# A change to a kernel

A Trainium2 kernel in Tile for eight cores. Each change is traced through the code before it is run; then its result is given, and at the end why.

## The inputs

From the reference program:

~~~python
D_MODEL = 1024
BATCH = 1
SEQ = 1024
DEPTH = 1
DEC_BATCH = 1
DEC_SEQ = 256
PAST_LEN = 128
GRID_W = 64
GDN_HEADS = 4
GDN_DK = 128
GDN_DV = 128
CONV_K = 5
CHUNK = 64
ATT_HEADS = 4
ATT_KV_HEADS = 2
ATT_HD = 128
ATT_GROUP = ATT_HEADS // ATT_KV_HEADS
Q_BLOCK = 128
ROPE_THETA = 10000.0
D_FF = 4 * D_MODEL
EPS = 1e-6
GDN_QK = GDN_HEADS * GDN_DK
GDN_VW = GDN_HEADS * GDN_DV
GDN_CONV_W = 2 * GDN_QK + GDN_VW
ATT_Q = ATT_HEADS * ATT_HD
ATT_KV = ATT_KV_HEADS * ATT_HD
MIX_WIDTH = GDN_VW + ATT_Q
IN_SIZES = (GDN_CONV_W, GDN_VW, GDN_HEADS, GDN_HEADS, GDN_HEADS, GDN_HEADS, ATT_Q, ATT_KV, ATT_KV)
IN_WIDTH = sum(IN_SIZES)
kernel_name = "hybrid_bidir_gdn_axial_gqa_encoder"
_drawn_inputs = setup_float32
def setup_float32(seed: int = 0) -> dict:
    key = jax.random.key(0)
    ks = jax.random.split(key, 20)
    f32 = jnp.float32
    def gain(k, shape):
        return 1.0 + 0.1 * jax.random.normal(k, shape, f32)
    dt = jnp.exp(jax.random.uniform(ks[6], (DEPTH, 2, GDN_HEADS), f32, math.log(0.001), math.log(0.1)))
    dt_bias = dt + jnp.log(-jnp.expm1(-dt))
    A_log = jnp.log(jax.random.uniform(ks[7], (DEPTH, 2, GDN_HEADS), f32, 1.0, 16.0))
    return {
        "x_prompt": jax.random.normal(ks[0], (BATCH, SEQ, D_MODEL), f32),
        "x_sample": jax.random.normal(ks[1], (DEC_BATCH, DEC_SEQ, D_MODEL), f32),
        "norm_mix_pre": gain(ks[2], (DEPTH, D_MODEL)),
        "w_in": jax.random.normal(ks[3], (DEPTH, D_MODEL, IN_WIDTH), f32) * D_MODEL ** -0.5,
        "conv_w": jax.random.normal(ks[4], (DEPTH, CONV_K, GDN_CONV_W), f32) * CONV_K ** -0.5,
        "A_log_f": A_log[:, 0],
        "A_log_b": A_log[:, 1],
        "dt_bias_f": dt_bias[:, 0],
        "dt_bias_b": dt_bias[:, 1],
        "gdn_norm_w": gain(ks[8], (DEPTH, GDN_DV)),
        "q_norm_w": gain(ks[9], (DEPTH, ATT_HD)),
        "k_norm_w": gain(ks[10], (DEPTH, ATT_HD)),
        "w_out": jax.random.normal(ks[11], (DEPTH, MIX_WIDTH, D_MODEL), f32) * MIX_WIDTH ** -0.5,
        "norm_mix_post": gain(ks[12], (DEPTH, D_MODEL)),
        "norm_mlp_pre": gain(ks[13], (DEPTH, D_MODEL)),
        "w_up": jax.random.normal(ks[14], (DEPTH, D_MODEL, D_FF), f32) * D_MODEL ** -0.5,
        "w_down": jax.random.normal(ks[15], (DEPTH, D_FF, D_MODEL), f32) * D_FF ** -0.5,
        "norm_mlp_post": gain(ks[16], (DEPTH, D_MODEL)),
    }
def setup_float32(seed=0):
    import zlib
    import numpy as np
    out = dict(_drawn_inputs(seed))
    spreads = {}
    factors = {'q_norm_w': 3.855, 'k_norm_w': 3.766}
    for name, (base, spread) in spreads.items():
        noise = np.random.default_rng([zlib.crc32(name.encode()), seed]).standard_normal(out[name].shape)
        drawn = base * np.exp(spread * noise) if base else spread * noise
        out[name] = __import__('jax').numpy.asarray(drawn.astype(out[name].dtype))
    for name, factor in factors.items():
        out[name] = (out[name] * factor).astype(out[name].dtype)
    return out
def setup_inputs():
    return {k: jnp.asarray(v).astype(jnp.bfloat16) for k, v in setup_float32(0).items()}
~~~

## The kernel

This version passes the check below. Parts that the changes do not touch are left out, as marked.

~~~python
import numpy as np
import ml_dtypes
from contextlib import ExitStack
from concourse import mybir, bass
import concourse.tile as tile
from concourse.libnrt import PhysicalAddress, get_dma_mask_from_physical, logical_to_physical_core_id
BF = mybir.dt.bfloat16
F32 = mybir.dt.float32
U16 = mybir.dt.uint16
AF = mybir.ActivationFunctionType
# ... lines 11 to 17 stand in the diff
    tgt = arm.logical - arm.logical % 8 + r
    phys = logical_to_physical_core_id(tgt, arm.node_id_4)
    pa = PhysicalAddress.from_phys(phys, node_id=arm.node_id_4)
    return dict(pid=pa.pnc, routing_id=pa.rid, dma_engine_mask=get_dma_mask_from_physical(arm.pa.phys, phys))
def incs_from(arm, r):
    src = logical_to_physical_core_id(arm.logical - arm.logical % 8 + r, arm.node_id_4)
    return bin(get_dma_mask_from_physical(src, arm.pa.phys)).count("1")
def make_tables():
    bf = ml_dtypes.bfloat16
    p = np.arange(128)
    ident = np.eye(128)
    negf = np.where(p[None, :] >= p[:, None], 0.0, -1e30)
    negr = np.where(p[None, :] <= p[:, None], 0.0, -1e30)
    uf = (p[:, None] <= p[None, :]).astype(np.float32)
    ur = (p[:, None] >= p[None, :]).astype(np.float32)
    cb = np.concatenate([ident, negf, negr, np.ones((128, 128)), uf, ur], 1).astype(bf)
    cf = np.concatenate([uf, ur, np.ones((128, 128), np.float32)], 1).astype(np.float32)
    pd = np.zeros((2, 128, 308), np.float32)
    for d in range(2):
        for j in range(128):
            pd[d, 127 - j if d else j, j] = 1
            n = 32 * (3 - j // 32) + j % 32
            pd[d, 127 - n if d else j, 128 + j] = 1
        for j in range(4):
            pd[d, (j ^ 1) if d else j, 256 + j] = 1
        for c in range(47):
# ... lines 44 to 46 left out
            pd[d, r, 260 + c] = 1
    pd = pd.astype(bf)
    msk = np.zeros((128, 2, 7, 64), np.uint16)
    for ty in range(2):
        for l in range(7):
            s = 1 << l
            cols = [c for c in range(128) if (c // s) % 2 == ty]
            for ci, c in enumerate(cols):
                for r in range(128):
# ... lines 56 to 62 stand in the diff
            tt = (1024 if i < 4 else 256) - 1 - n if d else n
            row = (tt // 64).astype(np.float32)[:, None] * inv[None, :]
# ... lines 65 to 72 stand in the diff
        for o, blk in enumerate([d, 2 + d, 1 - d, 3 - d]):
# ... lines 74 to 80 stand in the diff
        self.off, self.made = {}, {}
    def want(self, name, shape, dtype, p0, p1):
        n = int(np.prod(shape[1:])) * (4 if dtype == F32 else 2)
        self.spec.append((name, shape, dtype, p0, p1, (n + 31) // 32 * 32))
    def plan(self):
        placed = []
        for s in sorted(self.spec, key=lambda s: (-s[5], s[3])):
            busy = sorted((o, o + q[5]) for o, q in placed if not (q[4] < s[3] or s[4] < q[3]))
            at = 0
            for a, b in busy:
                if at + s[5] <= a:
                    break
                at = max(at, b)
            assert at + s[5] <= self.limit, (s[0], at, s[5])
            placed.append((at, s))
            self.off[s[0]] = at
        self.top = max(o + s[5] for o, s in placed)
        self.by = {s[0]: s for s in self.spec}
    def get(self, name):
        if name not in self.made:
            _, shape, dtype, _, _, _ = self.by[name]
            self.made[name] = self.pool.tile(list(shape), dtype, name=name, offset=self.off[name])
        return self.made[name]
def kernel(tc, ins, outs):
# ... lines 105 to 112 left out
    V, S, T, G = nc.vector, nc.scalar, nc.tensor, nc.gpsimd
    SYNC = mybir.DependencyInfo(mybir.DependencyClass.Sync, mybir.DependencyReason.DATA)
    NOSYNC = mybir.DependencyInfo(mybir.DependencyClass.NoSync, mybir.DependencyReason.DATA)
    def after(a, b, info=SYNC):
        tc.add_manual_dep(a.ins, b.ins.name, info, reason="order")
    with ExitStack() as ctx:
        ctx.enter_context(nc.allow_non_contiguous_dma(reason="column slices"))
        RP = ctx.enter_context(tc.sbuf_pool(name="rot", bufs=2))
        AP_ = ctx.enter_context(tc.sbuf_pool(name="arena", bufs=1))
        PF = ctx.enter_context(tc.psum_pool(name="pf", bufs=2))
        PR = ctx.enter_context(tc.psum_pool(name="pr", bufs=2))
        PA = ctx.enter_context(tc.psum_pool(name="pa", bufs=2))
        PB = ctx.enter_context(tc.psum_pool(name="pb", bufs=1))
        turn = [0]
        def ps(ty=None):
            if ty is None:
                ty = turn[0] = 1 - turn[0]
            if ty == 0:
                return PF.tile([128, 512], F32, name="psf", tag="psf")
            return PR.tile([128, 512], F32, name="psr", tag="psr")
        def pa():
            return PA.tile([128, 512], F32, name="psa", tag="psa")
        A = Arena(AP_, 196000)
        W = A.want
        for n in range(3):
            W(f"wu{n}", [128, 8, 1024], BF, 0, 5 if n < 1 else 6)
        W("wu3", [128, 8, 1024], BF, 4, 6)
        W("wo", [128, 8, 1024], BF, 2, 4)
        W("wd0", [128, 8, 1024], BF, 2, 7)
# ... lines 142 to 148 left out
        W("kv", [128, 2, 2, 640], BF, 0, 3)
# ... lines 150 to 154 left out
        W("osnd", [128, 5, 128], BF, 3, 4)
        W("orcv", [128, 5, 128], BF, 0, 4)
        W("cb", [128, 768], BF, 0, 8)
# ... lines 158 to 187 stand in the diff
                W(f"M{l}_{ty}", [128, 5, 128], BF, 0, 3)
            W(f"Xi_{ty}", [128, 5, 128], BF, 0, 3)
            W(f"VK_{ty}", [128, 5, 256], BF, 2, 3)
# ... lines 191 to 195 left out
            W(f"mt_{ty}", [128, 5, 128], BF, 3, 3)
            W(f"qp_{ty}", [128, 5, 128], BF, 3, 3)
        W("junk", [128, 1024], BF, 0, 0)
# ... lines 199 to 207 stand in the diff
            W(n, [128, 8, 160], BF, 4, 5 if n == "mixw" else 7)
        W("hm", [128, 8, 160], BF, 4, 6)
        W("act", [128, 32, 160], BF, 5, 7)
        W("x1t0", [112, 1024], BF, 5, 8)
# ... lines 212 to 218 stand in the diff
            W(n, [128, w], F32, a, b)
        for ty in range(2):
            W(f"gh_{ty}", [128, 10], BF, 2, 3)
# ... lines 222 to 228 stand in the diff
        kvh = nc.s_assert_within(pid >> 2, 0, 1, skip_runtime_bounds_check_because="pid is below 8")
        dd = pid & 1
        cat = [g_("cat0"), g_("cat1")]
        snd = [g_("snd0"), g_("snd1")]
        land, kv, X0, X1 = g_("land"), g_("kv"), g_("X0"), g_("X1")
        G0, Gp, G1, orcv = g_("G0"), g_("Gp"), g_("G1"), g_("orcv")
        x5 = [land[:, 1024 * i:1024 * i + 1024] for i in range(5)]
        hT = land[:, 5120:5120 + 5184].rearrange("p (k t) -> p k t", k=8)
# ... lines 237 to 242 left out
        pl0 = S.preload_act_table_set("silu_and_others")
        with tc.collective(replica_groups=[list(range(8))],
                           shared_outs=[cat[0][:], cat[1][:], land[:], kv[:], X1[:], G1[:], orcv[:]],
                           sems=7) as cc:
            s_att, s_gdn, s_o, s_c1, s_c0, s_f0, s_f1 = cc.sems
            cb, cf, pd, msk = g_("cb"), g_("cf"), g_("pd"), g_("msk")
            ident = cb[:, 0:128]
            neg = [cb[:, 128:256], cb[:, 256:384]]
            ones_b = cb[:, 384:512]
            ub = [cb[:, 512:640], cb[:, 640:768]]
            uu = [cf[:, 0:128], cf[:, 128:256]]
            ones_f = cf[:, 256:384]
            pdir = pd[:, 0:128]
            pdb = pd[:, 128:256]
            mskv = msk[:].bitcast(U16).rearrange("p (a l s) -> p a l s", a=2, l=7)
            sp = ins["x_prompt"][0]
            ss = ins["x_sample"][0]
            dma = nc.sync.dma_start
            wv = g_("wv")
            xh = g_("xh")
            for i in range(4):
                dma(out=x5[i], in_=sp[bass.ds(dd * (896 - 256 * i) + 128 * i, 128), :])
                if i == 0:
                    dma(out=pd[:], in_=d_pd[bass.ds(dd, 1)].squeeze(0))
                    dma(out=wv[0:15, :], in_=ins["conv_w"][0].rearrange("j (g x) -> (j g) x", g=3)[:, bass.ds(hh * 128, 128)])
            dma(out=x5[4], in_=ss[bass.ds(dd * 128, 128), :])
            dma(out=xh[0:2, :], in_=sp[bass.ds(512 - dd * 2, 2), :])
            dma(out=xh[2:4, :], in_=ss[bass.ds(128 - dd * 2, 2), :])
            for j, n in ((3, "norm_mix_pre"), (0, "norm_mix_post"), (1, "norm_mlp_pre"), (2, "norm_mlp_post")):
# ... lines 272 to 278 stand in the diff
            for j, n in enumerate(["A_log_f", "A_log_b", "dt_bias_f", "dt_bias_b"]):
                dma(out=aux[:, 4 * j:4 * j + 4], in_=ins[n][0:1, :].partition_broadcast(128))
            dma(out=wz[:, :, 0:128], in_=wi[:, :, bass.ds(hh * 128 + 1536, 128)])
# ... lines 282 to 290 stand in the diff
            dma(out=msk[:].bitcast(U16), in_=d_msk[:])
            xa, xb = g_("xa"), g_("xb")
            dma(out=xa[:], in_=sp[bass.ds(dd * 512 + hh * 128, 128), :])
            dma(out=xb[:], in_=ss[bass.ds(dd * 128 + hh * 32, 32), :])
# ... lines 295 to 298 left out
            for n in range(2):
                for q in range(2):
                    dma(out=wu[n][:, :, 512 * q:512 * q + 512], in_=wuv[:, :, 1024 * n + 512 * q:1024 * n + 512 * q + 512])
            wcol, diag = g_("wcol"), g_("diag")
            pw = pa()
            pwb = pw[:].bitcast(BF)
            T.transpose(pwb[:, 0:47], wv[:], pd[0:47, 260:307])
            V.tensor_copy(wcol[:], pwb[:, 0:47])
            nwb = wcol[:, 39:47].unsqueeze(2)
# ... lines 308 to 311 left out
            def stat(i):
                s_, n = stage(i)
                if i in (2, 5):
                    junk = g_("junkv")
                    V.scalar_tensor_tensor(junk[0:n, :], s_, 1.0 / 1024, s_, op0=ALU.mult, op1=ALU.mult, accum_out=sst[0:n, i:i + 1])
                else:
                    junk = g_("junk")
# ... lines 319 to 322 left out
            def diag_r(i):
                s_, n = stage(i)
                dr = drs[i] = RP.tile([128, 128], BF, name="dr", tag="dr", bufs=3)
                if i < 5:
                    V.tensor_scalar(dr[:], pdir, rst[:, i:i + 1], None, op0=ALU.mult)
                    pts[i] = []
                    for hf in range(2):
                        pt = ps()
# ... lines 331 to 333 left out
                else:
                    V.tensor_scalar(dr[0:4, 0:4], pd[0:4, 256:260], rst[0:4, i:i + 1], None, op0=ALU.mult)
                    pt = pts[i] = pa()
                    for k in range(8):
                        T.matmul(pt[:, 4 * k:4 * k + 4], lhsT=s_[:, 128 * k:128 * k + 128], rhs=dr[0:4, 0:4], start=True, stop=True)
            def evac(i, hf):
                if i == 5:
                    pv = pts[5][:, 0:32].rearrange("p (k t) -> p k t", k=8)
# ... lines 342 to 344 left out
                pt = pts[i][hf]
# ... lines 346 to 385 left out
            G.tensor_tensor(at3, aux[:].unsqueeze(1).to_broadcast([128, 4, 16]), oh[:, 1], op=ALU.mult)
            V.tensor_reduce(aux4[:], at3, axis=AX.X, op=ALU.add)
            after(V.tensor_tensor(diag[:], ident.unsqueeze(1).to_broadcast([128, 15, 128]),
                                  wcol[:, 0:15].unsqueeze(2).to_broadcast([128, 15, 128]), op=ALU.mult), ev, NOSYNC)
            zs, gates = g_("zs"), g_("gates")
            silus = []
            def base(i):
                return 2 + 128 * i if i < 4 else 518
            for i in range(5):
                pp = pa()
                for k in range(8):
                    T.matmul(pp[:, 0:128], lhsT=hT[:, k, base(i):base(i) + 128], rhs=wz[:, k, :], start=(k == 0), stop=(k == 7))
                silus.append(S.activation(zs[:, i, :], pp[:, 0:128], AF.Silu))
            pT = g_("pT")
            for half in range(2):
                for g in range(3):
                    pp = ps()
                    for k in range(8):
# ... lines 404 to 409 stand in the diff
                    T.matmul(pg_[:, 4 * i:4 * i + 4], lhsT=hT[:, k, base(i):base(i) + 128], rhs=gw[:, k, :], start=(k == 0), stop=(k == 7))
            V.tensor_copy(gates[:], pg_[:, 0:20])
            for i in range(5):
# ... lines 413 to 418 left out
                silus.append(S.activation(X0[:, i, :], pc[:, 0:384], AF.Silu))
            pl1 = S.preload_act_table_set("natural_log_exp_and_others")
# ... lines 421 to 423 left out
            def act(out, in_, func, **kw):
                a = S.activation(out, in_, func, **kw)
                after(a, pl1, NOSYNC)
                return a
# ... lines 428 to 433 stand in the diff
            eb, beta, u, na, gg, ea = v52("eb"), v52("beta"), v52("u"), v52("na"), v52("gg"), g_("ea")
            act(eb, gv[:, :, :, 0], AF.Exp, scale=-1.0)
            V.tensor_scalar(eb, eb, 1.0, None, op0=ALU.add)
            V.reciprocal(beta, eb)
            av = aux4[:].rearrange("p (d c) -> p d c", d=2)
            V.tensor_tensor(u, gv[:, :, :, 1], av[:, :, 1].unsqueeze(1).to_broadcast([128, 5, 2]), op=ALU.add)
            V.scalar_tensor_tensor(na, u, -1.0, u, op0=ALU.mult, op1=ALU.min)
            act(na, na, AF.Exp)
            act(na, na, AF.Ln, bias=1.0)
            V.scalar_tensor_tensor(u, u, 0.0, na, op0=ALU.max, op1=ALU.add)
            act(ea[:], av[:, :, 0], AF.Exp)
            V.scalar_tensor_tensor(gg, u, -1.0, ea[:].unsqueeze(1).to_broadcast([128, 5, 2]), op0=ALU.mult, op1=ALU.mult)
            for dst, o in ((G0, 0), (Gp, 1)):
                V.tensor_copy(dst[:, 0, :], beta[:, :, o])
                V.tensor_copy(dst[:, 1, :], gg[:, :, o])
            sq = g_("sq")
            sl = g_("sl")[:].rearrange("p (a b) -> p a b", a=5)
            for i in range(5):
                V.tensor_tensor(sq[:, i], X0[:, i, 0:256], X0[:, i, 0:256], op=ALU.mult)
                V.tensor_reduce(sl[:, i, :], sq[:, i].rearrange("p (b c) -> p b c", b=2), axis=AX.X, op=ALU.add)
# ... lines 454 to 462 left out
            for arm in tc.SwitchCoreId([mybir.EngineType.Pool]):
                me = arm.logical % 8
                cc.remote_dma(X1[:], X0[:], remote_sem=s_gdn, **peer_of(arm, me ^ 1))
                cc.remote_dma(G1[:], Gp[:], remote_sem=s_gdn, **peer_of(arm, me ^ 1))
                cc.wait_inc(s_gdn, 2 * incs_from(arm, me ^ 1), acquire=[X1[:], G1[:]])
# ... lines 468 to 470 left out
            def gdn_pre(ty):
                X, Gt = XS[ty], GS[ty]
                n = f"_{ty}"
                pg = ps(ty)
# ... lines 475 to 477 left out
                V.tensor_tensor(gq[:], Gt[:, 1, :], gh[:, 0, :], op=ALU.subtract)
                V.tensor_copy(gh[:, 1, :], gq[:])
                V.tensor_tensor(gq[:], gh[:, 0, :], gh[:, 1, :], op=ALU.add)
                T.matmul(pg[:, 0:5], lhsT=uu[ty], rhs=gq[:], start=True, stop=True)
                T.matmul(pg[:, 5:10], lhsT=ones_f, rhs=gq[:], start=True, stop=True)
# ... lines 483 to 489 stand in the diff
                act(ex[:, 2, :], dl[:], AF.Exp)
                V.tensor_scalar(nb[:, 0, :], Gt[:, 0, :], -1.0, None, op0=ALU.mult)
                V.tensor_tensor(nb[:, 1, :], nb[:, 0, :], ex[:, 0, :], op=ALU.mult)
                VK, KB, ke, qd, AQ = g_("VK" + n), g_("KB" + n), g_("ke" + n), g_("qd" + n), g_("AQ" + n)
# ... lines 494 to 500 stand in the diff
                        T.matmul(pe[:, 0:128], lhsT=gh[:, a, c:c + 1].to_broadcast([128, 128]), rhs=ub[ty], start=(a == 0), stop=False)
                    T.matmul(pe[:, 0:128], lhsT=ident, rhs=neg[ty], start=False, stop=True)
                    ET = RP.tile([128, 128], BF, name="ET", tag="ET", bufs=3)
                    act(ET[:], pe[:, 0:128], AF.Exp, bias=ngc[:, c:c + 1])
                    ptb = pe[:, 128:320].bitcast(BF)
                    T.transpose(ptb[:, 0:128], k_[:, c], ident)
                    T.transpose(ptb[:, 128:256], KB[:, c, :], ident)
                    T.transpose(ptb[:, 256:384], q_[:, c], ident)
                    TT = RP.tile([128, 384], BF, name="TT", tag="TT", bufs=3)
                    if c % 2:
                        S.copy(TT[:], ptb[:, 0:384])
                    else:
                        V.tensor_copy(TT[:], ptb[:, 0:384])
                    pq = ps(ty)
                    T.matmul(pq[:, 0:256], lhsT=TT[:, 0:128], rhs=TT[:, 128:384], start=True, stop=True)
# ... lines 516 to 522 stand in the diff
                ex = EX[ty]
                q_, k_, v_ = X[:, :, 0:128], X[:, :, 128:256], X[:, :, 256:384]
                def bc(a):
                    return a.unsqueeze(2).to_broadcast([128, 5, 128])
                G.tensor_tensor(VKs[ty][:, :, 0:128], v_, bc(Gt[:, 0, :]), op=ALU.mult)
                G.tensor_tensor(VKs[ty][:, :, 128:256], k_, bc(nb[:, 1, :]), op=ALU.mult)
                G.tensor_tensor(KE[ty][:], k_, bc(ex[:, 2, :]), op=ALU.mult)
                G.tensor_tensor(QD[ty][:], q_, bc(ex[:, 0, :]), op=ALU.mult)
            def inv_level(ty, l):
                s = 1 << l
                e, lt = ty, 1 - ty
                AQ, Xi, Ti, M = QK[ty], g_(f"Xi_{ty}"), g_(f"M0_{ty}"), g_(f"M{l}_{ty}")
                def cols(ap, w):
                    return ap.rearrange("p (n two s) -> p n two s", two=2, s=s)[:, :, w, :]
                def colsc(t, w):
                    return t[:].rearrange("p c (n two s) -> p (c n) two s", two=2, s=s)[:, :, w, :]
                pm = ps(ty)
                for c in range(5):
                    s_ = ident if l == 0 else Ti[:, c, :]
                    T.matmul(pm[:, 64 * c:64 * c + 64], lhsT=AQ[:, c, 0, :], rhs=cols(s_, e), start=True, stop=True)
                V.copy_predicated(colsc(M, e).rearrange("p (c n) s -> p c n s", c=5),
                                  mskv[:, ty, l, :].rearrange("p (n s) -> p n s", s=s).unsqueeze(1).to_broadcast([128, 5, 64 // s, s]),
                                  pm[:, 0:320].rearrange("p (c n s) -> p c n s", c=5, s=s))
                if 0 < l < 6:
                    pq = ps(ty)
                    for c in range(5):
                        T.matmul(pq[:, 64 * c:64 * c + 64], lhsT=Xi[:, c, :], rhs=cols(M[:, c, :], e), start=True, stop=True)
                    S.copy(colsc(Ti, e), pq[:, 0:320].rearrange("p (n s) -> p n s", s=s))
                px = ps(ty)
                for c in range(5):
                    T.matmul(px[:, 64 * c:64 * c + 64], lhsT=M[:, c, :], rhs=cols(Xi[:, c, :], lt), start=True, stop=True)
                S.copy(colsc(Xi, lt), px[:, 0:320].rearrange("p (n s) -> p n s", s=s))
            def gdn_post(ty):
                n = f"_{ty}"
                uw, mt, qp, Xi = g_("uw" + n), g_("mt" + n), g_("qp" + n), g_("Xi" + n)
                AQ, ke, qd, ex = QK[ty], KE[ty], QD[ty], EX[ty]
                for c in (range(5) if ty == 0 else (3, 2, 1, 4, 0)):
                    pu = ps(ty)
                    T.matmul(pu[:, 0:256], lhsT=Xi[:, c, :], rhs=VKs[ty][:, c, :], start=True, stop=True)
                    S.copy(uw[:, c, :], pu[:, 0:256])
                    pz = ps(ty)
                    T.matmul(pz[:, 0:128], lhsT=qd[:, c, :], rhs=ident, start=True, stop=False)
                    T.matmul(pz[:, 0:128], lhsT=uw[:, c, 128:256], rhs=AQ[:, c, 1, :], start=False, stop=True)
                    T.matmul(pz[:, 128:256], lhsT=uw[:, c, 128:256], rhs=ke[:, c, :], start=True, stop=True)
                    S.copy(qp[:, c, :], pz[:, 0:128])
                    V.scalar_tensor_tensor(mt[:, c, :], ident, ex[:, 1, c:c + 1], pz[:, 128:256], op0=ALU.mult, op1=ALU.add)
                UW[ty], MT[ty], QP[ty] = uw, mt, qp
            oown, osnd = g_("oown"), g_("osnd")
            def scan(seq, first):
                S_prev = None
                for ty, c in seq:
                    S_new = None
                    if (ty, c) != seq[-1]:
# ... lines 576 to 579 left out
                        S_new = RP.tile([128, 128], BF, name=f"S{first}", tag=f"S{first}", bufs=3)
                        V.tensor_copy(S_new[:], pn[:, 0:128])
                    po = ps(0)
                    T.matmul(po[:, 0:128], lhsT=QK[ty][:, c, 1, :], rhs=UW[ty][:, c, 0:128], start=True, stop=S_prev is None)
                    if S_prev is not None:
# ... lines 585 to 640 stand in the diff
            for q in range(2):
# ... lines 642 to 650 stand in the diff
                pb = PB.tile([128, 1024], F32, name="pb", tag="pb")
                if i < 4:
                    nk = 8
                    T.matmul(pb[:, 0:512], lhsT=qT[:, i, :], rhs=kv[:, 0, 0, 0:512], start=True, stop=True)
                    T.matmul(pb[:, 512:1024], lhsT=qT[:, i, :], rhs=kv[:, 1, 0, 0:512], start=True, stop=True)
                    vs = [kv[:, a, 1, 128 * t:128 * t + 128] for a in range(2) for t in range(4)]
                else:
                    nk = 2
                    T.matmul(pb[:, 0:128], lhsT=qT[:, i, :], rhs=kv[:, 0, 0, 512:640], start=True, stop=True)
                    T.matmul(pb[:, 128:256], lhsT=qT[:, i, :], rhs=kv[:, 1, 0, 512:640], start=True, stop=True)
                    vs = [kv[:, a, 1, 512:640] for a in range(2)]
# ... lines 662 to 671 stand in the diff
                    T.transpose(ptb[:, 128 * k:128 * k + 128], pr[:, 128 * k:128 * k + 128], ident)
                prT = RP.tile([128, 1024], BF, name="prT", tag="prT", bufs=1)
                V.tensor_copy(prT[:, 0:nn], ptb[:, 0:nn])
                po = pa()
                for k in range(nk):
                    T.matmul(po[:, 0:128], lhsT=prT[:, 128 * k:128 * k + 128], rhs=vs[k], start=(k == 0), stop=(k == nk - 1))
                V.reciprocal(sm[:], sm[:])
                oo = RP.tile([128, 128], BF, name="oo", tag="oo")
                V.tensor_scalar(oo[:], po[:, 0:128], sm[:], None, op0=ALU.mult)
                pf = pa()
# ... lines 682 to 689 left out
            def cat_exchange(kind, sem):
                for arm in tc.SwitchCoreId([mybir.EngineType.Pool]):
                    me = arm.logical % 8
                    d, h = me & 1, me >> 1
                    tot = 0
                    for k in range(1, 4):
                        t = (h + k) % 4
                        cc.remote_dma(cat[kind][:, h, :], snd[kind][:, slot(t, d), :], remote_sem=sem, **peer_of(arm, 2 * t + d))
                        tot += incs_from(arm, 2 * t + d)
                    G.tensor_copy(cat[kind][:, h, :], snd[kind][:, slot(h, d), :])
# ... lines 700 to 721 stand in the diff
                cc.wait_inc(s_o, incs_from(arm, me ^ 1), acquire=[orcv[:]])
            cat_exchange(1, s_c1)
            so, og = g_("so"), g_("og")
            V.tensor_tensor(oown[:], oown[:], orcv[:], op=ALU.add)
            for i in range(5):
                jk = RP.tile([128, 128], BF, name="junks", tag="junks")
                S.activation(jk[:], oown[:, i, :], AF.Square, accum_out=so[:, i:i + 1])
            rsqrt_act(so[:], so[:], 1.0 / 128)
            pt = pa()
            ptb = pt[:].bitcast(BF)
            for i in range(5):
                V.scalar_tensor_tensor(og[:, i, :], oown[:, i, :], so[:, i:i + 1], zs[:, i, :], op0=ALU.mult, op1=ALU.mult)
                ogt = T.transpose(ptb[:, 128 * i:128 * i + 128], og[:, i, :], pdir if i < 4 else pdb)
            V.tensor_copy(snd[0][:, :, 0:128], ptb[:, 0:512].rearrange("p (a b) -> p a b", a=4))
            V.tensor_copy(snd[0][:, :, 128:160], ptb[:, 512:640].rearrange("p (a b) -> p a b", a=4))
# ... lines 737 to 739 left out
            pbw = PB.tile([128, 1024], F32, name="pb", tag="pb")
# ... lines 741 to 749 left out
            pr = pa()
# ... lines 751 to 779 left out
            def up(g):
                pp = ps()
# ... lines 782 to 807 left out
            for b, (t0, nt) in enumerate(TB):
                pt = pa()
                ptb = pt[:].bitcast(BF)
# ... lines 811 to 818 left out
            for b, (t0, nt) in enumerate(TB):
                mg = [(0, 4), (4, 4)] if b == 0 else [(0, 4), (4, 4)]
                pss = pa()
                pt = pa()
                ptb = pt[:].bitcast(BF)
                for m0, nm in mg:
                    pp = ps()
# ... lines 826 to 841 left out
                for arm in tc.SwitchCoreId([mybir.EngineType.Pool]):
                    me = arm.logical % 8
                    sem = (s_f0, s_f1)[b]
                    if me == 0:
                        cc.wait_inc(sem, sum(incs_from(arm, s) for s in range(1, 8)), acquire=[land[:]])
                    else:
                        d, h = me & 1, me >> 1
                        if b == 0:
                            c0 = 1024 * (h + 4 * d)
                            dst = land[0:112, c0:c0 + 1024]
                        else:
                            dst = land[64 * d:64 * d + 48, 8192 + 1024 * h:9216 + 1024 * h]
                        cc.remote_dma(dst, fin[b], remote_sem=sem, **peer_of(arm, 0))
# ... lines 855 to 865 left out
~~~

## The check

Each version is built for the chip and then run in the instruction-level simulator with its race detector on. The run must end, and the outputs must be finite and agree with the reference within bounds. A version can fail by a data race, a semaphore race, a deadlock, NaN or inf, wrong values, a read of memory that it has not written, or a refusal by the build. The simulator fills memory that was never written with NaN and refuses most reads of bytes that still belong to an earlier tile. Tile gives a tile its slot at its first write; tiles of one tag take their slots in the order in which the code first writes them, while other ready work may be reordered; a deadlock over slots is found when the kernel is built. The race detector takes semaphore waits and drains, with what follows from them, as order. Queue order serves between TensorE's matmuls and transposes, except in the row-tile case below; on another engine it does not order a compute instruction's write after an earlier compute instruction's read, whatever the distance. It also counts as data races, when nothing orders them, two engines on one PSUM bank and 32-partition quadrant, reads included; two matmuls from different row tiles of one tiling mode into one bank and quadrant; and two Pool instructions in which different Q7 cores both read or both write the same 16 partitions, the cores being counted from each operand's start partition. A wait on an engine's compute instruction covers its earlier compute instructions. Most reads of SBUF or PSUM bytes last written under another tensor's name are refused, padding included.

## Change 1, to the kernel above

~~~diff
--- before.py
+++ after.py
@@ -11,7 +11,6 @@
 ALU = mybir.AluOpType
 AX = mybir.AxisListType
 EPS = 1e-6
-DBG = None
 def input_shard_spec():
     return {}
 def peer_of(arm, r):
@@ -56,7 +55,7 @@
                     if r // (2 * s) == c // (2 * s) and (r // s) % 2 != ty:
                         msk[r, ty, l, ci] = 1
     inv = 10000.0 ** (-np.arange(32, dtype=np.float32) / 32).astype(np.float32)
-    rope = np.zeros((2, 128, 5, 2, 2, 32), np.float32)
+    rope = np.zeros((2, 128, 5, 3, 2, 32), np.float32)
     for d in range(2):
         for i in range(5):
             n = (128 * i + p) if i < 4 else p
@@ -65,8 +64,10 @@
             col = (tt % 64).astype(np.float32)[:, None] * inv[None, :]
             rope[d, :, i, 0, 0] = np.cos(row)
             rope[d, :, i, 0, 1] = np.cos(col)
-            rope[d, :, i, 1, 0] = np.sin(row)
-            rope[d, :, i, 1, 1] = np.sin(col)
+            rope[d, :, i, 1, 0] = -np.sin(row)
+            rope[d, :, i, 1, 1] = -np.sin(col)
+            rope[d, :, i, 2, 0] = np.sin(row)
+            rope[d, :, i, 2, 1] = np.sin(col)
     oh = np.zeros((8, 2, 4, 16), np.float32)
     for c in range(8):
         d, h = c & 1, c >> 1
@@ -74,7 +75,7 @@
             oh[c, 0, o, 4 * blk + h] = 1
             oh[c, 1, o, 4 * blk + h] = 1
     oh = oh.reshape(8, 128).astype(bf)
-    return cb, cf, pd, msk.reshape(128, 896), rope.reshape(2, 128, 640), oh
+    return cb, cf, pd, msk.reshape(128, 896), rope.reshape(2, 128, 960), oh
 class Arena:
     def __init__(self, pool, limit):
         self.pool, self.limit, self.spec = pool, limit, []
@@ -158,30 +159,35 @@
         W("cf", [128, 384], F32, 0, 3)
         W("pd", [128, 308], BF, 0, 4)
         W("msk", [128, 896], BF, 0, 3)
-        W("xa", [128, 1024], BF, 0, 3)
-        W("xb", [32, 1024], BF, 0, 3)
+        W("xa", [128, 1024], BF, 0, 1)
+        W("xb", [32, 1024], BF, 0, 1)
         W("wcol", [128, 47], F32, 0, 8)
         W("diag", [128, 15, 128], BF, 0, 1)
         W("rowb", [128, 3, 128], BF, 0, 1)
-        W("rstq", [128, 5, 2], F32, 1, 3)
+        W("rstq", [128, 5], F32, 1, 3)
+        W("rstk", [128, 5], F32, 1, 2)
         W("zs", [128, 5, 128], BF, 1, 4)
         W("qT", [128, 5, 128], BF, 1, 3)
         W("xh", [4, 1024], BF, 0, 0)
         W("wg", [128, 8, 3, 128], BF, 0, 1)
-        W("wt", [128, 8, 384], BF, 0, 1)
+        W("wtq", [128, 8, 128], BF, 0, 2)
+        W("wtk", [128, 8, 256], BF, 0, 1)
         W("wz", [128, 8, 128], BF, 0, 1)
         W("gw", [128, 8, 4], BF, 0, 1)
         W("wgt", [128, 8, 16], BF, 0, 1)
         W("pT", [128, 3, 648], BF, 1, 1)
-        W("rope", [128, 5, 2, 2, 32], F32, 0, 1)
-        W("ctab", [128, 5, 2, 2, 2, 32], F32, 0, 1)
-        W("stab", [128, 5, 2, 2, 2, 32], F32, 0, 1)
+        W("rope", [128, 5, 3, 2, 32], F32, 0, 1)
+        for qk in range(2):
+            W(f"ctab{qk}", [128, 5, 2, 2, 32], F32, 0, 2 - qk)
+            W(f"stab{qk}", [128, 5, 2, 2, 32], F32, 0, 2 - qk)
         W("oh", [128, 2, 4, 16], BF, 0, 1)
         W("aux", [128, 16], BF, 0, 1)
         W("wv", [47, 128], BF, 0, 0)
         W("gtmp", [128, 8, 4, 16], F32, 0, 0)
         W("sq", [128, 5, 256], BF, 1, 1)
-        W("qk16", [128, 5, 2, 128], BF, 1, 2)
+        W("q16", [128, 5, 128], BF, 1, 2)
+        W("k16", [128, 5, 128], BF, 1, 1)
+        W("t2", [128, 5, 128], F32, 1, 2)
         W("xk", [128, 5, 128], F32, 1, 2)
         for ty in range(2):
             for l in range(7):
@@ -199,9 +205,9 @@
         W("junkv", [128, 1024], BF, 0, 0)
         W("oown", [128, 5, 128], F32, 3, 4)
         W("og", [128, 5, 128], BF, 4, 4)
-        W("xT", [128, 8, 160], BF, 3, 5)
-        W("xw", [128, 8, 160], BF, 3, 4)
-        W("wpp", [128, 8], F32, 3, 4)
+        W("xT", [128, 8, 160], BF, 0, 5)
+        W("xw", [128, 8, 160], BF, 0, 4)
+        W("wpp", [128, 8], F32, 0, 4)
         W("mix2", [128, 8, 160], BF, 4, 5)
         W("r1b", [128, 160], BF, 4, 5)
         for n in ("sqm", "mixw", "x1"):
@@ -212,7 +218,7 @@
         W("x1t1", [48, 1024], BF, 5, 8)
         W("fw", [128, 8, 160], BF, 7, 8)
         small = [("tick", 1, 2, 2), ("epsc", 1, 0, 8), ("sst", 6, 0, 0), ("rst", 6, 0, 0), ("gws", 32, 0, 0), ("atmp", 64, 0, 0), ("aux4", 4, 0, 2),
-                 ("ssqk", 10, 1, 2), ("eb", 10, 1, 2), ("beta", 10, 1, 2), ("u", 10, 1, 2), ("na", 10, 1, 2), ("ea", 2, 1, 2),
+                 ("ssq", 5, 1, 2), ("ssk", 5, 1, 2), ("eb", 10, 1, 2), ("beta", 10, 1, 2), ("u", 10, 1, 2), ("na", 10, 1, 2), ("ea", 2, 1, 2),
                  ("gg", 10, 1, 2), ("sl", 10, 1, 2), ("so", 5, 3, 4), ("mhalf", 6, 0, 0), ("gates", 20, 1, 2),
                  ("r1", 160, 4, 4), ("sA", 2, 5, 8), ("r22", 2, 5, 8), ("sF0", 1, 7, 8), ("sF1", 1, 7, 8)]
         for n, w, a, b in small:
@@ -222,7 +228,6 @@
             for n, w in (("gq", 5), ("gc", 10), ("ngc", 5), ("ex", 15), ("dl", 5), ("nb", 10)):
                 W(f"{n}_{ty}", [128, w], F32, 2, 3)
         A.plan()
-        print("arena top", A.top)
         g_ = A.get
         pid = nc.sync.partition_id()
         hh = nc.s_assert_within(pid >> 1, 0, 3, skip_runtime_bounds_check_because="pid is below 8")
@@ -272,7 +277,7 @@
                 G.dma_start(out=wv[15 + 8 * j:23 + 8 * j, :], in_=ins[n][0].rearrange("(k p) -> k p", p=128))
             dma(out=cb[:], in_=d_cb[:])
             wi = ins["w_in"][0].rearrange("(k p) c -> p k c", p=128)
-            wg, wt, wz, wgt = g_("wg"), g_("wt"), g_("wz"), g_("wgt")
+            wg, wtq, wtk, wz, wgt = g_("wg"), g_("wtq"), g_("wtk"), g_("wz"), g_("wgt")
             oh, aux, rowb, rope = g_("oh"), g_("aux"), g_("rowb"), g_("rope")
             dma(out=wgt[:], in_=wi[:, :, 2048:2064])
             dma(out=oh[:], in_=d_oh[bass.ds(pid, 1), :].partition_broadcast(128))
@@ -282,9 +287,9 @@
             for g in range(3):
                 dma(out=wg[:, :, g, :], in_=wi[:, :, bass.ds(hh * 128 + 512 * g, 128)])
             dma(out=cf[:], in_=d_cf[:])
-            dma(out=wt[:, :, 0:128], in_=wi[:, :, bass.ds(hh * 128 + 2064, 128)])
-            dma(out=wt[:, :, 128:256], in_=wi[:, :, bass.ds(kvh * 128 + 2576, 128)])
-            dma(out=wt[:, :, 256:384], in_=wi[:, :, bass.ds(kvh * 128 + 2832, 128)])
+            dma(out=wtk[:, :, 0:128], in_=wi[:, :, bass.ds(kvh * 128 + 2576, 128)])
+            dma(out=wtk[:, :, 128:256], in_=wi[:, :, bass.ds(kvh * 128 + 2832, 128)])
+            dma(out=wtq[:], in_=wi[:, :, bass.ds(hh * 128 + 2064, 128)])
             for j, n in enumerate(["gdn_norm_w", "q_norm_w", "k_norm_w"]):
                 dma(out=rowb[:, j, :], in_=ins[n][0:1, :].partition_broadcast(128))
             dma(out=rope[:].rearrange("p a b c d -> p (a b c d)"), in_=d_rope[bass.ds(dd, 1)].squeeze(0))
@@ -404,6 +409,21 @@
                         T.matmul(pp[:, 0:324], lhsT=wg[:, k, g, :], rhs=hT[:, k, 324 * half:324 * half + 324],
                                  start=(k == 0), stop=(k == 7))
                     S.copy(pT[:, g, 324 * half:324 * half + 324], pp[:, 0:324])
+            xT = g_("xT")
+            pt = pa()
+            ptb = pt[:].bitcast(BF)
+            for k in range(8):
+                T.transpose(ptb[:, 128 * k:128 * k + 128], xa[:, 128 * k:128 * k + 128], ident)
+            V.tensor_copy(xT[:, :, 0:128], ptb.rearrange("p (k t) -> p k t", k=8))
+            pt = pa()
+            ptb = pt[:].bitcast(BF)
+            for k in range(8):
+                T.transpose(ptb[:, 32 * k:32 * k + 32], xb[:, 128 * k:128 * k + 128], ident[0:32, 0:32])
+            V.tensor_copy(xT[:, :, 128:160], ptb[:, 0:256].rearrange("p (k t) -> p k t", k=8))
+            xw = g_("xw")
+            wpp = g_("wpp")
+            V.tensor_tensor(wpp[:], wcol[:, 15:23], wcol[:, 23:31], op=ALU.mult)
+            V.tensor_tensor(xw[:], xT[:], wcol[:, 23:31].unsqueeze(2).to_broadcast([128, 8, 160]), op=ALU.mult)
             pg_ = pa()
             for i in range(5):
                 for k in range(8):
@@ -428,6 +448,72 @@
             def rsqrt_act(out, in_, scale):
                 act(out, in_, AF.Ln, bias=epsc[0:in_.shape[0], :], scale=scale)
                 act(out, out, AF.Exp, scale=-0.5)
+            tabs = []
+            for qk in range(2):
+                ct, st = g_(f"ctab{qk}"), g_(f"stab{qk}")
+                tabs.append((ct[:].rearrange("p i a j f -> p i (a j f)"), st))
+                w4 = rowb[:, 1 + qk, :].rearrange("p (a j f) -> p a j f", a=2, j=2)
+                for j in range(2):
+                    V.tensor_tensor(ct[:, :, :, j, :], rope[:, :, 0], w4[:, :, j, :].unsqueeze(1).to_broadcast([128, 5, 2, 32]), op=ALU.mult)
+                    V.tensor_tensor(st[:, :, :, j, :], rope[:, :, 1 + j], w4[:, :, 1 - j, :].unsqueeze(1).to_broadcast([128, 5, 2, 32]), op=ALU.mult)
+            xk, t2 = g_("xk"), g_("t2")
+            def rotate(qk, i0, n, src, dst):
+                ct, st = tabs[qk]
+                V.tensor_tensor(xk[:, i0:i0 + n], src, ct[:, i0:i0 + n], op=ALU.mult)
+                sv = src.rearrange("p i (a j f) -> p i a j f", a=2, j=2)
+                tv = t2[:, i0:i0 + n].rearrange("p i (a j f) -> p i a j f", a=2, j=2)
+                for j in range(2):
+                    V.tensor_tensor(tv[:, :, :, j], sv[:, :, :, 1 - j], st[:, i0:i0 + n, :, j], op=ALU.mult)
+                G.tensor_tensor(dst[:, i0:i0 + n], xk[:, i0:i0 + n], t2[:, i0:i0 + n], op=ALU.add)
+            def square_sums(i0, n, src, ss_):
+                for i in range(n):
+                    junk = RP.tile([128, 128], BF, name="junks", tag="junks")
+                    act(junk[:], src[:, i], AF.Square, accum_out=ss_[:, i0 + i:i0 + i + 1])
+            def kv_matmuls():
+                pk = PB.tile([128, 1024], F32, name="pb", tag="pb")
+                p4 = pa()
+                for i in range(5):
+                    dst = pk[:, 256 * i:256 * i + 256] if i < 4 else p4[:, 0:256]
+                    for k in range(8):
+                        T.matmul(dst, lhsT=hT[:, k, base(i):base(i) + 128], rhs=wtk[:, k, :], start=(k == 0), stop=(k == 7))
+                return pk, p4
+            def kv_finish(pk, p4):
+                ssk, rstk, k16 = g_("ssk"), g_("rstk"), g_("k16")
+                for i0, n, t in ((0, 4, pk), (4, 1, p4)):
+                    tv = t[:, 0:256 * n].rearrange("p (i c) -> p i c", i=n)
+                    S.copy(kv[:, 0, 1, 128 * i0:128 * (i0 + n)].rearrange("p (i c) -> p i c", i=n), tv[:, :, 128:256])
+                    square_sums(i0, n, tv[:, :, 0:128], ssk)
+                    rotate(1, i0, n, tv[:, :, 0:128], xk)
+                rsqrt_act(rstk[:], ssk[:], 1.0 / 128)
+                V.tensor_tensor(k16[:], xk[:], rstk[:].unsqueeze(2).to_broadcast([128, 5, 128]), op=ALU.mult)
+                pt = pa()
+                ptb = pt[:].bitcast(BF)
+                for i in range(5):
+                    T.transpose(ptb[:, 128 * i:128 * i + 128], k16[:, i, :], ident)
+                V.tensor_copy(kv[:, 0, 0, :], ptb[:, 0:640])
+                for arm in tc.SwitchCoreId([mybir.EngineType.Pool]):
+                    me = arm.logical % 8
+                    cc.remote_dma(kv[:, 1], kv[:, 0], remote_sem=s_att, **peer_of(arm, me ^ 1))
+            rstq, qT = g_("rstq"), g_("qT")
+            def queries():
+                ssq, q16 = g_("ssq"), g_("q16")
+                for i0, n in ((0, 4), (4, 1)):
+                    pq = pa()
+                    for i in range(n):
+                        for k in range(8):
+                            T.matmul(pq[:, 128 * i:128 * i + 128], lhsT=hT[:, k, base(i0 + i):base(i0 + i) + 128], rhs=wtq[:, k, :],
+                                     start=(k == 0), stop=(k == 7))
+                    tv = pq[:, 0:128 * n].rearrange("p (i c) -> p i c", i=n)
+                    square_sums(i0, n, tv, ssq)
+                    rotate(0, i0, n, tv, q16)
+                rsqrt_act(rstq[:], ssq[:], 1.0 / 128)
+                V.tensor_scalar(rstq[:], rstq[:], 128.0 ** -0.5, None, op0=ALU.mult)
+                pt = pa()
+                ptb = pt[:].bitcast(BF)
+                for i in range(5):
+                    T.transpose(ptb[:, 128 * i:128 * i + 128], q16[:, i, :], ident)
+                S.copy(qT[:], ptb[:, 0:640].rearrange("p (i c) -> p i c", i=5))
+            pk, p4 = kv_matmuls()
             gv = gates[:].rearrange("p (i d c) -> p i d c", i=5, d=2)
             def v52(n):
                 return g_(n)[:].rearrange("p (i d) -> p i d", i=5)
@@ -483,7 +569,7 @@
                 gc, ngc, dl = g_("gc" + n), g_("ngc" + n), g_("dl" + n)
                 ex = g_("ex" + n)[:].rearrange("p (a b) -> p a b", a=3)
                 nb = g_("nb" + n)[:].rearrange("p (a b) -> p a b", a=2)
-                first = V.tensor_copy(gc[:], pg[:, 0:10])
+                V.tensor_copy(gc[:], pg[:, 0:10])
                 V.tensor_scalar(ngc[:], gc[:, 0:5], -1.0, None, op0=ALU.mult)
                 V.tensor_tensor(dl[:], gc[:, 5:10], gc[:, 0:5], op=ALU.subtract)
                 act(g_("ex" + n)[:, 0:10], gc[:], AF.Exp)
@@ -494,7 +580,7 @@
                 q_, k_, v_ = X[:, :, 0:128], X[:, :, 128:256], X[:, :, 256:384]
                 def bc(a):
                     return a.unsqueeze(2).to_broadcast([128, 5, 128])
-                for c in range(5):
+                def chunk(c):
                     V.tensor_scalar(KB[:, c, :], k_[:, c], nb[:, 0, c:c + 1], None, op0=ALU.mult)
                     pe = ps(ty)
                     for a in range(2):
@@ -516,7 +602,7 @@
                     V.tensor_tensor(AQ[:, c], pq[:, 0:256].rearrange("p (a b) -> p a b", a=2),
                                     ET[:].unsqueeze(1).to_broadcast([128, 2, 128]), op=ALU.mult)
                 EX[ty], QD[ty], VKs[ty], KE[ty], QK[ty] = ex, qd, VK, ke, AQ
-                return first
+                return chunk
             def gdn_scale(ty):
                 X, Gt = XS[ty], GS[ty]
                 nb = g_(f"nb_{ty}")[:].rearrange("p (a b) -> p a b", a=2)
@@ -585,56 +671,27 @@
                         T.matmul(po[:, 0:128], lhsT=QP[ty][:, c, :], rhs=S_prev[:], start=False, stop=True)
                     S.copy((oown if ty == 0 else osnd)[:, c, :], po[:, 0:128])
                     S_prev = S_new
-            gdn_pre(0)
+            pre_f = gdn_pre(0)
+            pre_f(0)
+            pre_r = gdn_pre(1)
+            for c in range(4):
+                pre_r(c)
+                pre_f(c + 1)
+            pre_r(4)
+            kv_finish(pk, p4)
+            queries()
+            gdn_scale(0)
+            gdn_scale(1)
             for l in range(7):
                 inv_level(0, l)
-            ctab, stab = g_("ctab"), g_("stab")
-            for qk in range(2):
-                w4 = rowb[:, 1 + qk, :].rearrange("p (a j f) -> p a j f", a=2, j=2)
-                for j in range(2):
-                    V.tensor_tensor(ctab[:, :, qk, :, j, :], rope[:, :, 0], w4[:, :, j, :].unsqueeze(1).to_broadcast([128, 5, 2, 32]), op=ALU.mult)
-                    V.tensor_tensor(stab[:, :, qk, :, j, :], rope[:, :, 1], w4[:, :, 1 - j, :].unsqueeze(1).to_broadcast([128, 5, 2, 32]), op=ALU.mult)
-            ssqk, qk16, xk, rstq, qT = g_("ssqk"), g_("qk16"), g_("xk"), g_("rstq"), g_("qT")
-            for i in range(5):
-                pp = pa()
-                for k in range(8):
-                    T.matmul(pp[:, 0:384], lhsT=hT[:, k, base(i):base(i) + 128], rhs=wt[:, k, :], start=(k == 0), stop=(k == 7))
-                S.copy(kv[:, 0, 1, 128 * i:128 * i + 128], pp[:, 256:384])
-                for qk in range(2):
-                    junk = RP.tile([128, 128], BF, name="junks", tag="junks")
-                    S.activation(junk[:], pp[:, 128 * qk:128 * qk + 128], AF.Square, accum_out=ssqk[:, 2 * i + qk:2 * i + qk + 1])
-                t1 = RP.tile([128, 2, 2, 2, 32], F32, name="t1", tag="t1")
-                t2 = RP.tile([128, 2, 2, 2, 32], F32, name="t2", tag="t2")
-                pv = pp[:, 0:256].rearrange("p (q a j f) -> p (q a) j f", q=2, a=2, j=2)
-                sv = stab[:, i].rearrange("p q a j f -> p (q a) j f")
-                t2v = t2[:].rearrange("p q a j f -> p (q a) j f")
-                V.tensor_tensor(t1[:].rearrange("p q a j f -> p (q a j f)"), pp[:, 0:256],
-                                ctab[:, i].rearrange("p q a j f -> p (q a j f)"), op=ALU.mult)
-                for j in range(2):
-                    V.tensor_tensor(t2v[:, :, j, :], pv[:, :, 1 - j, :], sv[:, :, j, :], op=ALU.mult)
-                for qk in range(2):
-                    o4 = (qk16[:, i, 0, :] if qk == 0 else xk[:, i, :]).rearrange("p (a j f) -> p a j f", a=2, j=2)
-                    G.tensor_tensor(o4[:, :, 0, :], t1[:, qk, :, 0, :], t2[:, qk, :, 0, :], op=ALU.subtract)
-                    G.tensor_tensor(o4[:, :, 1, :], t1[:, qk, :, 1, :], t2[:, qk, :, 1, :], op=ALU.add)
-            rsqrt_act(rstq[:].rearrange("p a b -> p (a b)"), ssqk[:], 1.0 / 128)
-            for i in range(5):
-                V.tensor_scalar(qk16[:, i, 1, :], xk[:, i, :], rstq[:, i, 1:2], None, op0=ALU.mult)
-                pt = pa()
-                ptb = pt[:].bitcast(BF)
-                T.transpose(ptb[:, 0:128], qk16[:, i, 0, :], ident)
-                T.transpose(ptb[:, 128:256], qk16[:, i, 1, :], ident)
-                S.copy(qT[:, i, :], ptb[:, 0:128])
-                V.tensor_copy(kv[:, 0, 0, 128 * i:128 * i + 128], ptb[:, 128:256])
-            V.tensor_scalar(rstq[:], rstq[:], 128.0 ** -0.5, None, op0=ALU.mult)
+                inv_level(1, l)
+            V.tensor_tensor(zs[:], zs[:], rowb[:, 0, :].unsqueeze(1).to_broadcast([128, 5, 128]), op=ALU.mult)
             for arm in tc.SwitchCoreId([mybir.EngineType.Pool]):
                 me = arm.logical % 8
-                cc.remote_dma(kv[:, 1], kv[:, 0], remote_sem=s_att, **peer_of(arm, me ^ 1))
                 cc.wait_inc(s_att, incs_from(arm, me ^ 1), acquire=[kv[:, 1]])
             got = G.tensor_copy(g_("tick")[:], kv[:, 1, 0, 0:1])
-            gdn_pre(1)
-            gdn_scale(0)
-            gdn_scale(1)
             gdn_post(0)
+            gdn_post(1)
             wo, wd0 = g_("wo"), g_("wd0")
             for q in range(2):
                 after(dma(out=wu[2][:, :, 512 * q:512 * q + 512], in_=wuv[:, :, 2048 + 512 * q:2560 + 512 * q]), got)
@@ -642,9 +699,6 @@
                 after(dma(out=wo[:, 4 * q:4 * q + 4], in_=wov[:, 4 * q:4 * q + 4]), got)
             for q in range(2):
                 after(dma(out=wd0[:, 4 * q:4 * q + 4], in_=wdv[:, 4 * q:4 * q + 4]), got)
-            for l in range(7):
-                inv_level(1, l)
-            gdn_post(1)
             scan([(0, 0), (0, 1), (0, 2), (0, 3), (1, 3), (1, 2), (1, 1), (1, 0)], 0)
             scan([(0, 4), (1, 4)], 1)
             def attend(i):
@@ -662,10 +716,10 @@
                 nn = nk * 128
                 mx = RP.tile([128, 1], F32, name="mx", tag="mx")
                 V.tensor_reduce(mx[:], pb[:, 0:nn], axis=AX.X, op=ALU.max)
-                V.scalar_tensor_tensor(mx[:], mx[:], -1.0, rstq[:, i, 0:1], op0=ALU.mult, op1=ALU.mult)
+                V.scalar_tensor_tensor(mx[:], mx[:], -1.0, rstq[:, i:i + 1], op0=ALU.mult, op1=ALU.mult)
                 pr = RP.tile([128, 1024], BF, name="pr", tag="pr", bufs=1)
                 sm = RP.tile([128, 1], F32, name="sm", tag="sm")
-                act(pr[:, 0:nn], pb[:, 0:nn], AF.Exp, bias=mx[:], scale=rstq[:, i, 0:1], accum_out=sm[:])
+                act(pr[:, 0:nn], pb[:, 0:nn], AF.Exp, bias=mx[:], scale=rstq[:, i:i + 1], accum_out=sm[:])
                 pt = pa()
                 ptb = pt[:].bitcast(BF)
                 for k in range(nk):
@@ -700,22 +754,6 @@
                     cc.wait_inc(sem, tot, acquire=[cat[kind][:]])
             for i in range(5):
                 attend(i)
-            V.tensor_tensor(zs[:], zs[:], rowb[:, 0, :].unsqueeze(1).to_broadcast([128, 5, 128]), op=ALU.mult)
-            xT = g_("xT")
-            pt = pa()
-            ptb = pt[:].bitcast(BF)
-            for k in range(8):
-                T.transpose(ptb[:, 128 * k:128 * k + 128], xa[:, 128 * k:128 * k + 128], ident)
-            V.tensor_copy(xT[:, :, 0:128], ptb.rearrange("p (k t) -> p k t", k=8))
-            pt = pa()
-            ptb = pt[:].bitcast(BF)
-            for k in range(8):
-                T.transpose(ptb[:, 32 * k:32 * k + 32], xb[:, 128 * k:128 * k + 128], ident[0:32, 0:32])
-            V.tensor_copy(xT[:, :, 128:160], ptb[:, 0:256].rearrange("p (k t) -> p k t", k=8))
-            xw = g_("xw")
-            wpp = g_("wpp")
-            V.tensor_tensor(wpp[:], wcol[:, 15:23], wcol[:, 23:31], op=ALU.mult)
-            V.tensor_tensor(xw[:], xT[:], wcol[:, 23:31].unsqueeze(2).to_broadcast([128, 8, 160]), op=ALU.mult)
             for arm in tc.SwitchCoreId([mybir.EngineType.Pool]):
                 me = arm.logical % 8
                 cc.remote_dma(orcv[:], osnd[:], remote_sem=s_o, **peer_of(arm, me ^ 1))
~~~

### Trace

1. Hunks in order.
- `DBG` is dropped.
- The `rope` table goes from 640 to 960 columns.
- Arena entries: `rstq` becomes [128,5]. New are `rstk`, `wtq`, `wtk`, `ctab0/1`, `stab0/1`, `q16`, `k16`, `t2`, `ssq`, `ssk`. `xT`, `xw`, `wpp` now start in phase 0, and `xa`, `xb` end in phase 1.
- Weight loads are split into `wtk` and `wtq`.
- The `xT`/`xw` block moves up before `pg_`.
- Helpers `rotate`, `square_sums`, `kv_matmuls`, `kv_finish`, `queries` are new; `kv_matmuls()` runs before the gates.
- `gdn_pre` returns `chunk`; the two directions and their `inv_level` calls are interleaved.
- The `s_att` send moves into `kv_finish`, its wait stays later, and the `zs` product moves up.
- `attend` reads `rstq[:, i:i + 1]`.

2. Does the rope sign survive? Formerly half 0 was `t1 - t2` and half 1 `t1 + t2`, with t2 = x[1-j]·sin·w[1-j]. Now `stab` half j takes `rope[:, :, 1 + j]`: index 1 is -sin for j=0, index 2 is +sin for j=1, and the single Pool `add` gives the same two results. The row size is 5·3·2·32 = 960, matching `rope.reshape(2, 128, 960)` and the tile `[128, 5, 3, 2, 32]`. The declaration of `d_rope` is in left-out lines.

3. Weight columns. `wtk` columns 0:128 come from 2576 (keys) and 128:256 from 2832 (values); `kv_finish` takes `tv[:, :, 0:128]` as keys and `tv[:, :, 128:256]` as values. `wtq` comes from 2064. These are the offsets of the removed loads, and each tile is written whole before its matmuls.

4. PSUM of `kv_matmuls`. `pk` is 1024 fp32, two banks. i=0 covers 0:256 and i=1 covers 256:512 in the first bank; i=2 covers 512:768 and i=3 covers 768:1024 in the second; i=4 goes to `p4[:, 0:256]`. Does i=1's `start` spoil i=0? The Trainium skill's PSUM page says `first_mm` clears bits and not data over the bank; the group for i=0 has ended at k=7, and nothing accumulates there again. The groups run one after another, so the finished sums stay. In `queries`, four groups of 128 columns fill 512, exactly one bank, in the same way.

5. How long are these slots held? `pk` holds the only `pb` slot until `kv_finish`; the next `pb` tile is in `attend(0)`, which is written later. `p4` holds one of two `psa` slots. Between the two, `gdn_pre` and `chunk` use `ps(ty)`, so `psf` and `psr`, not `psa`. `kv_finish` finishes reading `p4` before its own `pt = pa()` is filled, since `k16` depends on `xk` of all five tiles. `queries` then asks for `pq`, `pq`, `pt` in turn, each released by its own readers. Lines 454-462, 468-470 and 475-477 are left out; one `psa` slot would still be free for them. No cycle is visible.

6. `rotate` operands. `V.tensor_tensor(xk[:, i0:i0 + n], src, ct[...])` has one PSUM input and one SBUF input, which the PSUM page allows. `sv[:, :, :, 1 - j]` is [128,n,2,32], with `st[:, i0:i0 + n, :, j]` and `tv[:, :, :, j]` of that same shape. The Pool add reads `xk` and `t2`, both SBUF, starting at partition 0, so each core stays on its own partitions. For keys `dst` is `xk` itself, elementwise in place. For queries `xk` and `t2` are overwritten by VectorE after the key product and the Pool add; Tile orders these by its tracking. ScalarE's `square_sums` and VectorE's reads share `pk`'s banks, and Tile serializes two engines within a tensor's bank.

7. Scaling. `ssk` columns 0..3 come from i0=0 and column 4 from i0=4; all five are written before `rsqrt_act(rstk[:], ssk[:], 1.0 / 128)`. `k16 = xk * rstk` repeats the old per-chunk product. `ssq` likewise; `rstq` gets 128^-0.5 and `attend` uses it both in `mx` and as `scale`. The transposes fill `ptb[:, 0:640]` of 1024 bf16 columns, and `kv[:, 0, 0, :]` is 640 wide. Rope acts before the row scale, with which it commutes.

8. Interleaving. `pre_f(0)`, then `gdn_pre(1)`, then for c=0 `pre_r(0)`, `pre_f(1)`; c=2 gives `pre_r(2)`, `pre_f(3)`; c=3 gives `pre_r(3)`, `pre_f(4)`; then `pre_r(4)`. Each direction gets all of 0..4. `chunk` closes over its own `ty`, `KB`, `gh`, `AQ`. Per `ty` only `pe` and `pq` are live together, two slots of one tag. `ET` and `TT` have three buffers, with writes and reads in chunk order. In `inv_level`, `pm` is read by `copy_predicated`, then `pq`, then `px`, on the direction's own tag. `gdn_scale` runs after both `EX`, `VKs` are set, and before either `gdn_post`. The dropped `first` return value was not used by the printed callers.

9. Exchange. `cc.remote_dma(kv[:, 1], kv[:, 0], remote_sem=s_att, ...)` now stands in its own switch, and `cc.wait_inc(s_att, incs_from(arm, me ^ 1), acquire=[kv[:, 1]])` in a later one. Every core sends before it waits, one send against one wait, and the intervening Pool work is local `gdn_scale`. `kv[:, 0]` is complete after the copies of keys and values. `s_att` has no other printed user. Neither a semaphore race nor a cross-core cycle follows.

10. Arena phases. Do short lifetimes hurt? `k16` is (1,1) and `ctab1`/`stab1` (0,1), yet `kv_finish` stands after `gdn_pre` has written phase-2 tiles. If `ctab1` shares bytes with, say, an `AQ` tile, that tile's first write waits for the key rotation, which needs only `pk`, `p4` and the tables, and none of `AQ`. In the other direction, `k16` placed over an `AQ` tile would wait for that tile's last reader in `gdn_post` or `scan`. Those need `gdn_scale`, whose Pool work is written after the kv switch, which itself needs `k16`. The data do not form a cycle, but a Pool order fixed by the switch would. Whether `k16` lies there needs the whole arena plan, whose lines are partly left out. That stays a risk without a printed overlap.

11. `rowb` (0,1) is read by the `zs` product after the inversion levels. The product needs only `zs` (silu done in phase 1) and `rowb`, so a later owner of those bytes can wait on it without a cycle. It also stands earlier than the read it replaces, which came after `attend`.

12. Early `xT`. `xa`, `xb`, `ident` and `wcol` are all written earlier, so `xT` reads written bytes. The transposes fill `ptb` 0:1024 and 0:256. `xT[:, :, 0:128]` and `128:160` cover the tile before `xw`. The printed reads of `xa` and `xb` end there, in agreement with lifetime (0,1).

13. Space. `rstq` halves and the rotating `t1`/`t2` pairs (1 KiB each, two buffers, 4 KiB in all) leave RP, while the arena gains the early `xT`, `xw` and `t2`, 2560 bytes each. The total cannot be formed; `plan` would assert on excess.

14. Weighing: arithmetic, shapes, banks, slots and semaphores all close. The riskiest new access is `k16`, first written after phase-2 tiles; the chain `pk`→`xk`→`k16`→`kv` uses nothing from `gdn_pre`, and no printed line puts `k16` over a long-lived tile. The forecast is a pass, with a slot deadlock as the leading alternative.

Verdict before the run: it passes the check (chance of passing: 70 in 100).

### Result

The version deadlocked.

~~~text
concourse.bass_interp.DeadlockException: Deadlock detected!
Tile wd3_10496 (needed by I-10599, InstDMACopy from kernel.py::835) is waiting for a slot of tag 'offset=24576 bytes=16384 bufs=1 align_bytes=32' of pool 'arena' (bufs=1); all of that tag's slots are held by wu0_189.
Tile k16_2481 (needed by I-2504, InstTensorTensor from kernel.py::488) is waiting for a slot of tag 'offset=133632 bytes=1280 bufs=1 align_bytes=32' of pool 'arena' (bufs=1); live tiles on the bytes of that tag's free slots: AQ_0_2302.
Tile psf_3899 (needed by I-3900, InstMatmult from kernel.py::647) is waiting for a slot of tag 'psf' (without tag= or offset=, a tile's tag is its name) of pool 'pf' (bufs=2); all of that tag's slots are held by psf_3890, psf_3893.
Tile uw_0_3887 (needed by I-3892, InstTensorCopy from kernel.py::648) is waiting for a slot of tag 'offset=119296 bytes=2560 bufs=1 align_bytes=32' of pool 'arena' (bufs=1); all of that tag's slots are held by ctab0_603.
If the tiles on a line above must be live at the same time, raise bufs= for their tag or give some of them another tag.
If tiles on the same bytes must be live at the same time, give one of them other bytes, for example with offset= or a larger ring window.
Core 0, ins I-2506, InstMatmult from kernel.py::492 deadlocked waiting for instruction I-2504, InstTensorTensor from kernel.py::488 to complete in instruction I-2506
Core 0, ins I-2507, InstMatmult from kernel.py::492 deadlocked waiting for instruction I-2504, InstTensorTensor from kernel.py::488 to complete in instruction I-2507
Core 0, ins I-2507, InstMatmult from kernel.py::492 deadlocked waiting for instruction I-2506, InstMatmult from kernel.py::492 to start in instruction I-2507
Core 0, ins I-2508, InstMatmult from kernel.py::492 deadlocked waiting for instruction I-2506, InstMatmult from kernel.py::492 to start in instruction I-2508
Core 0, ins I-2509, InstMatmult from kernel.py::492 deadlocked waiting for instruction I-2507, I
~~~

## Trying a fix

Step 10 names this fault: `k16_2481`, declared (1,1), waits at offset 133632 for `AQ_0_2302`, written earlier in program order. `AQ_0` needs `uw_0`, which waits for `ctab0_603`, read by `queries` behind `k16`. The repair gives the scaled keys phase-2 bytes; `q16` already has them. The message is cut.

~~~diff
--- before.py
+++ after.py
@@ -187,5 +187,4 @@
         W("sq", [128, 5, 256], BF, 1, 1)
         W("q16", [128, 5, 128], BF, 1, 2)
-        W("k16", [128, 5, 128], BF, 1, 1)
         W("t2", [128, 5, 128], F32, 1, 2)
         W("xk", [128, 5, 128], F32, 1, 2)
@@ -479,5 +478,5 @@
                 return pk, p4
             def kv_finish(pk, p4):
-                ssk, rstk, k16 = g_("ssk"), g_("rstk"), g_("k16")
+                ssk, rstk, k16 = g_("ssk"), g_("rstk"), g_("q16")
                 for i0, n, t in ((0, 4, pk), (4, 1, p4)):
                     tv = t[:, 0:256 * n].rearrange("p (i c) -> p i c", i=n)
~~~

The scaled keys land in `q16`, whose lifetime (1,2) keeps it off `AQ_0`. The key transposes read it before the query rotation overwrites it, and Tile orders that reuse. No phase gains bytes, though dropping an entry may shift later placements. `ctab1`, `stab1` and `rowb` also outlive their phases, but they are written first and their last readers need no phase-2 tile. A pass is likely; a second slot cycle is the main risk. Chance of passing: 80 in 100.

The patched version passed the check.

The run confirms that the shared bytes end the deadlock; the patched version was not run on a chip. The patch cures the fault but gives up the separate `k16`: the query rotation's write now waits for the key transposes. The forecast's "their last readers need no phase-2 tile" is false as written: the key rotation writes `xk` and `t2`, both (1,2), and the product that reads `rowb` writes `zs`, (1,4). Their declared phases include 2, so they share no bytes with a tile of phase 2, and no wait on such a tile follows from them. That `q16` stays off `AQ_0` rests on a left-out declaration. `ctab1`/`stab1` still end in phase 1.

## Why change 1 failed

The rule, from the arena's `plan` and the order of first writes: tiles whose declared phases do not meet may share bytes, and the later-written one waits for the last use of the earlier one.

One link that closes the cycle is the reuse of `xk`. In `queries()`, the product of `rotate(0, ...)` that reads `ctab0` also overwrites `xk`, so it waits until the `k16` product has read it. The tag `psa` gives a second link: `pq` of `queries()` may be first written only after `pt` of `kv_finish`, whose first write is a transpose of `k16`, and that same product reads `pq`. Giving the queries their own `xk` would therefore not have been enough.

Before the change, the scaled keys were written to `qk16`, declared (1,2), which matched its place after `gdn_pre(0)`.

On a chip. The build stops while the instructions are being ordered, so no program exists and nothing reaches a chip.

The trace in hindsight. Step 10 quoted the right place, then set the fault aside as "a risk without a printed overlap". The code already showed a lifetime that was false: `plan` treats `k16` as dead from phase 2 on, and `kv_finish(pk, p4)` follows `pre_r(4)`. Only the placement was unseen.

The same step said that "The data do not form a cycle". It did not follow the reuse of `xk` or the order of first writes on `psa`, through which the query rotation hangs on `k16`, and looked for the closing link in a Pool order instead.

Step 9 named `gdn_scale` as the Pool work between the send and the wait and left out the two Pool adds of `queries()`. They are local too, so its conclusion on the semaphore is not affected.

Step 14 rested the pass on `pk`→`xk`→`k16`→`kv` using nothing from `gdn_pre`. Data independence does not help when the slot itself belongs to an `AQ` tile. Its statement that the slots close was therefore false. Step 5's "No cycle is visible" covered only PSUM tags.

Step 10 also noticed that `ctab1`/`stab1` end in phase 1 and judged that a later owner waits without a cycle. The patched version leaves them so and passes, which agrees with that.

To carry over. When a change moves a first write or last read past tiles of a later phase, compare each arena tile's declared phases with where its accesses now stand. A tile first written after the phase it is declared to end in can wait for a later-phase tile whose release depends on it.
